# A change to a kernel

A Trainium2 kernel in raw Bass. Each change is traced through the code before it is run; then its result is given, and at the end why.

## The inputs

From the reference program:

~~~python
D_MODEL = 1024
BATCH = 1
SEQ = 1024
DEPTH = 1
DEC_BATCH = 8
DEC_SEQ = 1
PAST_LEN = 1024
PAGE_SIZE = 128
HEAD_DIM = 64
H_FOX = 6
H_SB = 6
FOX_W = H_FOX * HEAD_DIM
SB_W = H_SB * HEAD_DIM
D_LRU = D_MODEL - FOX_W - SB_W
LRU_BLOCKS = 4
LRU_BW = D_LRU // LRU_BLOCKS
LRU_C = 8.0
LRU_CONV = 4
D_FF = 2816
FFN_CONV = 3
Q_BLOCK = 128
DN_ALPHA = (2 * DEPTH) ** 0.25
DN_BETA = (8 * DEPTH) ** -0.25
LN_EPS = 1e-5
FGATE_BIAS = 3.0
IN_SIZES = (FOX_W, FOX_W, FOX_W, H_FOX, SB_W, SB_W, SB_W, D_LRU, D_LRU)
IN_SCALES = (1.0, 1.0, DN_BETA, 1.0, 1.0, 1.0, DN_BETA, 1.0, 1.0)
IN_SPLITS = tuple(int(v) for v in np.cumsum(IN_SIZES)[:-1])
kernel_name = "hybrid_fox_sb_rglru_step"
~~~

The reference program's inputs, by name, type and shape:

~~~text
x_prompt: float32 [1, 1024, 1024]
x_sample: float32 [8, 1, 1024]
cache_fox_k: float32 [1, 80, 128, 6, 64]
cache_fox_v: float32 [1, 80, 128, 6, 64]
cache_fox_logf: float32 [1, 80, 128, 6]
cache_sb_k: float32 [1, 80, 128, 6, 64]
cache_sb_v: float32 [1, 80, 128, 6, 64]
state_lru_h: float32 [1, 8, 256]
state_lru_conv: float32 [1, 8, 3, 256]
state_ffn_conv: float32 [1, 8, 2, 2816]
page_table: int32 [8, 8]
c_prompt: float32 [1, 1024]
c_sample: float32 [8, 1024]
w_ada: float32 [1, 1024, 6144]
b_ada: float32 [1, 6144]
w_in: float32 [1, 1024, 2822]
b_fgate: float32 [1, 6]
w_lru_conv: float32 [1, 4, 256]
b_lru_conv: float32 [1, 256]
w_rgate: float32 [1, 4, 64, 64]
b_rgate: float32 [1, 256]
w_igate: float32 [1, 4, 64, 64]
b_igate: float32 [1, 256]
lru_lambda: float32 [1, 256]
w_out: float32 [1, 1024, 1024]
ln1_g: float32 [1, 1024]
ln1_b: float32 [1, 1024]
w_up: float32 [1, 1024, 5632]
w_ffn_conv: float32 [1, 3, 2816]
b_ffn_conv: float32 [1, 2816]
w_down: float32 [1, 2816, 1024]
ln2_g: float32 [1, 1024]
ln2_b: float32 [1, 1024]
~~~

## The kernel

This version passes the check below. Parts that the changes do not touch are left out, as marked.

~~~python
import concourse.bass as bass
from concourse import mybir
from concourse.alu_op_type import AluOpType as ALU
from contextlib import ExitStack
F32 = mybir.dt.float32
F32R = mybir.dt.float32r
I32 = mybir.dt.int32
BF16 = mybir.dt.bfloat16
ACT = mybir.ActivationFunctionType
AX = mybir.AxisListType
ds = bass.ds
P = 128
def hybrid_step(nc, i, o):
    SEQ, D = i["x_prompt"].shape[1:]
    NB = i["x_sample"].shape[0]
    TOK = SEQ + NB
    NCH = 3
    CH = TOK // NCH
    KT = D // P
    TT = SEQ // P
    HD = i["cache_fox_k"].shape[4]
    H = i["cache_fox_k"].shape[3]
    W = H * HD
    WT = W // P
# ... lines 25 to 38 left out
    with ExitStack() as ctx:
        def sb(name, shape, dt=F32):
            return ctx.enter_context(nc.sbuf_tensor(name, shape, dt))
        def sem(name):
            return ctx.enter_context(nc.semaphore(name))
# ... lines 44 to 47 left out
        mix_scr = nc.dram_tensor("mix_scr", [2 * (W // P), P, SEQ], F32).ap()
        ps = ctx.enter_context(nc.psum_tensor("ps", [P, 8, 512], F32))
        psA, psB, psT = ps[:, 0:3], ps[:, 3:6], ps[:, 6:8]
        proj_ps = (psA, psB)
        ps_val, ps_dense = psB[:, 1], psB[:, 2]
        ident = sb("ident", [P, P])
        acts_hi = sb("acts_hi", [P, KT, TOK], F32R)
        acts_lo = sb("acts_lo", [P, KT, TOK], F32R)
# ... lines 56 to 116 left out
        qT = sbA("qT", [P, 2 * WT, SEQ])
# ... lines 118 to 148 left out
        q_flat = qT[:].rearrange("p a n -> p (a n)")
# ... lines 150 to 152 left out
        lg_out = qT[:, 2 * WT - 1, 512:512 + (TT + 1) * H].rearrange("p (t h) -> p t h", h=H)
# ... lines 154 to 205 left out
        wd_hi, wd_lo = acts_hi[:, :, 0:D], acts_lo[:, :, 0:D]
# ... lines 207 to 225 left out
        s_hs = sem("s_hs")
        s_wl = sems("s_wl", 2)
        s_whi = sem("s_whi")
        s_wlo = sem("s_wlo")
        s_pm = sem("s_pm")
        s_pe = sem("s_pe")
        s_te = sem("s_te")
        s_so = sem("s_so")
        s_sq = sem("s_sq")
        s_ko = sem("s_ko")
        s_kd = sem("s_kd")
        s_kl = sems("s_kl", NRING)
        s_ql = sems("s_ql", 2)
        s_km = sem("s_km")
        t_m = sem("t_m")
        t_e = sem("t_e")
        v_m = sem("v_m")
        v_h = sem("v_h")
        v_e = sem("v_e")
        v_l = sem("v_l")
        s_ms = sem("s_ms")
        s_mx = sem("s_mx")
        s_my = sem("s_my")
        s_tab = sem("s_tab")
        s_gw0 = sem("s_gw0")
        s_rows = sem("s_rows")
        s_vrow = sem("s_vrow")
        s_gw = sem("s_gw")
        r_d = sem("r_d")
        r_s = sem("r_s")
        s_lr = sem("s_lr")
        s_cc = sem("s_cc")
        d_d = sem("d_d")
        d_a = sem("d_a")
        g_wl = sems("g_wl", 2)
        g_wh = sem("g_wh")
        g_ws = sem("g_ws")
        g_pm = sem("g_pm")
        g_ev = sems("g_ev", 2)
        o_pm = sem("o_pm")
        o_ev = sem("o_ev")
        n_x = sems("n_x", 2)
        n_t = sem("n_t")
        n_r = sem("n_r")
# ... lines 270 to 312 left out
        NP2 = 2 * WT
        IN_TILES = [("q", 0), ("q", 1), ("q", 2), ("f", 0), ("k", 0), ("v", 0),
# ... lines 315 to 322 left out
        NIN = len(IN_TILES)
# ... lines 324 to 337 left out
        UNITS = [(t, qb, c) for t in range(NP2) for qb in range(TT)
                 for c in (range(qb // 4 + 1) if t < WT else reversed(range(qb // 4 + 1)))]
        NU = len(UNITS)
        UP = NU // NP2
        HALF_U = WT * UP
        LAG = 3
        V_LAG = 4
# ... lines 345 to 352 left out
        def closes(u):
            return u == NU - 1 or UNITS[u + 1][0:2] != UNITS[u][0:2]
# ... lines 355 to 377 left out
        LATE = 4 * UP
        LATE_SLOTS = [*range(LATE, LATE + 3), *range(LATE + 4, LATE + 13), *range(LATE + 15, LATE + 21)]
# ... lines 380 to 385 left out
        TOK_AT = {0: [("v", 0)]}
        for x in range(1, NP2):
            for kind in ("k", "v"):
                TOK_AT.setdefault(DONE_AT.get(NCH * tile_no(kind, x) + NCH - 1, -1) + 2, []).append((kind, x))
        TOK_AT.setdefault(DONE_AT[NCH * tile_no("q", 2 * WT - 1) + NCH - 1] + 2, []).append(("s", 1))
        TURN = {}
        order = [("k", 0)]
        for g in range(NU + LAG):
            if g >= LAG:
                order.append(("u", g - LAG))
            order += TOK_AT.get(g, [])
        for n, what in enumerate(order):
            TURN[what] = n
        assert max(SLOT_DENSE) == NU - 4 and at + 18 == NCH * NIN
        RED_AT = {}
        SB_K = 14
        for r in range(4, 2 * NB):
            RED_AT.setdefault(r - 4, []).append(r)
        for r in range(2 * NB):
# ... lines 405 to 411 stand in the diff
        NSET = 2 * NPG
        for n in range(NSET):
            g = V_AT + n + n // NPG
            BEFORE[g], AFTER[g] = "fv%d" % n, "sv%d" % n
        for bg in range(2):
            g = V_AT + (NPG + 1) * bg + NPG
            BEFORE[g], AFTER[g] = "fo%d" % bg, "so%d" % bg
        for t, g in enumerate((G0, G1)):
            AFTER[g], AFTER[g + 1], AFTER[g + 2] = "r%d0" % t, "r%d2" % t, "i%d1" % t
            BEFORE[g + 1], BEFORE[g + 2], BEFORE[g + 3] = "r%d1" % t, "i%d0" % t, "i%d2" % t
        assert len(AFTER) == 10 + NSET + 2 + 6 and len(BEFORE) == NSET + 2 + 6 and LATE + 4 >= V_AT + 2 * NPG + 2
        JOB = {u: u for u in range(PRE)}
        at = PRE
        for g in range(NU + V_LAG):
            for what in [BEFORE.get(g)] * (g in BEFORE) + SLOT_DENSE.get(g, []) + [AFTER.get(g)] * (g in AFTER):
                JOB[what] = at
                at += 1
        NJOB = at
        NKEYS = 4 * NB
# ... lines 431 to 436 left out
        HALVES = [u for u in range(NU) if UNITS[u][1] % 4 == 3 and closes(u)]
        LO_AT = {u + V_LAG + 1: n for n, u in enumerate(HALVES)}
        MIX_OUT = {u + V_LAG + 3: n for n, u in enumerate(HALVES[:-1])}
        def probs_of(u, hd):
            t, qb, c = UNITS[u]
            h = halves(u - c)[hd]
            return pr[:, h:h + c + 1].rearrange("p a n -> p (a n)")[:, 0:(qb + 1) * P]
        def dense_bank(u):
            return (psA[:, 2], psB[:, 2])[u % 2] if u < PRE else ps_dense
        def score_bank(u):
            return ps[:, u % 2 * 2:u % 2 * 2 + 2]
        ADA_AFTER = {1: 0, 3: 1, 5: 2, 7: 3, 9: 4, 11: 5, 13: 6, 14: 7}
        SCALE = HD ** -0.5
        BIG = 40.0
        LN_EXP = "natural_log_exp_and_others"
        DV = {}
        RV = {}
        DENSE_END = JOB[NCH * NIN - 1] + 1
        def y_bank(n):
            return (psT[:, 0:2], psB[:, 1:3])[n % 2]
        SPANS = [(0, 3 * P), (5 * P, TOK), (3 * P, 5 * P)]
        TILES = [(0, 1, 2), (5, 6, 7, TT), (3, 4)]
        ORDER = [tt for tiles in TILES for tt in tiles]
# ... lines 460 to 466 stand in the diff
        DAT = {tt: n for n, tt in enumerate(DORDER)}
        ND, LAST_Y = len(DSPANS), len(DORDER) - 2
        def tok_cols(tt):
            return slice(tt * P, tt * P + P) if tt < TT else slice(SEQ, TOK)
        def mm_bank(m):
# ... lines 472 to 482 stand in the diff
            return KT // 2 * (n // KT) + n % (KT // 2), n // (KT // 2) % 2
        block = ctx.enter_context(nc.Block())
        ADA1 = 2 * KT * P // 512
        ADA_COL = [0, 2, 1, 3, *range(4, 6 * KT * P // 512)]
        ADA_N = 6 * KT * P // 512
        assert ADA1 == 4 and ADA_N == ADA1 + 2 * WT + 2
        NSMALL = 16
        pools = (i["cache_fox_k"][0].rearrange("n t h d -> n t (h d)"),
                 i["cache_sb_k"][0].rearrange("n t h d -> n t (h d)"))
        ALPHA = 2.0 ** 0.25
        EPS = 1e-5
        NF = [sum(GROUPS[:k]) for k in range(len(GROUPS) + 1)]
        G_UP0 = [KT + 2 * NF[k] + KT * k for k in range(len(GROUPS))]
        G_DN0 = [KT + 2 * NF[k + 1] + KT * k for k in range(len(GROUPS))]
        w_out = i["w_out"][0].rearrange("(k p) n -> p k n", p=P)
        w_up = i["w_up"][0].rearrange("(k p) n -> p k n", p=P)
        w_down = i["w_down"][0].rearrange("(k p) n -> p k n", p=P)
        x_rows_d = i["x_prompt"][0].rearrange("(t p) d -> p t d", p=P)
        xs_rows_d = i["x_sample"].rearrange("b t d -> (b t) d")
# ... lines 502 to 505 left out
        def _(sp):
# ... lines 507 to 514 left out
            def w_load(n):
                if n >= 2:
                    sp.wait_ge(s_wlo, n - 1)
                cols = H if IN_TILES[n][0] == "f" else P
                sp.dma_start(w_raw[:, n % 2, :, 0:cols], w_in[:, :, in_col(n):in_col(n) + cols]).then_inc(s_wl[n % 2], 16)
# ... lines 520 to 523 left out
            for h in range(2):
                t = slice(h * TT // 2, (h + 1) * TT // 2)
# ... lines 526 to 551 left out
            def ring_free(n):
# ... lines 553 to 556 left out
                else:
                    kind, v = ring_set(n - NRING)
                    sp.wait_ge(s_pm, JOB[("fv%d", "sv%d")[kind] % v] + 1)
# ... lines 560 to 563 left out
            def k_pages(b, kind):
                j = NB * kind + b
                for half in range(2):
                    page_load(pools[kind], 2 * j + half, pages_of(b * NPG + NPG // 2 * half, 1))
                    if half == 0:
# ... lines 569 to 580 left out
            for n in range(2):
                sp.dma_start(f_scr[n], fparts[:, n]).then_inc(s_fs, 16)
            sp.wait_ge(s_fs, 32)
            sp.wait_ge(s_fz, 1)
            f_load(0)
            f_load(1)
            sp.wait_ge(s_fp, 2)
            sp.dma_start(o["p_fox_logf"][0, 0].rearrange("(t p) h -> p t h", p=P), lg_out[:, 0:TT]).then_inc(s_lo_, 16)
            sp.dma_start(o["s_fox_logf"][0, :, 0], lg_out[0:NB, TT]).then_inc(s_lo_, 16)
            for kind in range(2):
                for b in range(0 if kind else 2, NB):
                    k_pages(b, kind)
            for n in range(NSET):
                v_pages(n)
            sp.dma_start(o["s_lru_conv"][0, :, 0:2], i["state_lru_conv"][0, :, 1:3]).then_inc(s_cc, 16)
            sp.dma_start(o["s_ffn_conv"][0, :, 0:1], i["state_ffn_conv"][0, :, 1:2]).then_inc(s_cc, 16)
            def g_load(m, slot, src, nk=KT):
                sp.wait_ge(g_ws, m + 1)
                sp.dma_start(w_raw[:, slot, 0:nk], src).then_inc(g_wl[slot], 16)
# ... lines 600 to 611 stand in the diff
            for j in range(2):
                g_load(KT + j, j, w_up[:, :, j * DFF:j * DFF + P])
            sp.wait_ge(v_m, NU)
            sp.wait_ge(v_l, 2 * NP2)
            sp.dma_start(xs_hat[:, 0], xs_rows_d).then_inc(y_b, 16)
            for n, tt in enumerate(ORDER):
                if tt == TT:
                    continue
                if n >= 2:
                    sp.wait_ge(n_r, 6 * (n - 2) + 6)
                sp.dma_start(x_tile[:, n % 2], x_rows_d[:, tt]).then_inc(n_x[n % 2], 16)
            for k, gs in enumerate(GROUPS):
                with sp.Fori(1 if k == 0 else 0, gs) as f:
                    for j in range(2):
                        g_load(G_UP0[k] + 2 * f + j, j, w_up[:, :, ds((NF[k] + f) * P + j * DFF, P)])
                with sp.Fori(0, KT // 2) as t:
                    for j in range(2):
                        g_load(G_DN0[k] + 2 * t + j, j, w_down[:, NF[k]:NF[k] + gs, ds((2 * t + j) * P, P)], gs)
            sp.wait_ge(u_l, FT)
            sp.dma_start(ln2g[:], i["ln2_g"].to_broadcast([P, D])).then_inc(y_b, 16)
            sp.dma_start(ln2b[:], i["ln2_b"].to_broadcast([P, D])).then_inc(y_b, 16)
            for c in range(3):
                nf = min(8, FT - 8 * c)
                sp.wait_ge(y_f, 2 * c + 2)
                src, cols = ffn_rows[c][:, 0:nf], slice(8 * c * P, (8 * c + nf) * P)
                sp.dma_start(o["p_ffn_conv"][0, 0, :, cols].rearrange("r (f p) -> r f p", p=P), src[0:2]).then_inc(y_fs, 16)
                sp.dma_start(o["s_ffn_conv"][0, :, 1, cols].rearrange("r (f p) -> r f p", p=P), src[2:2 + NB]).then_inc(y_fs, 16)
# ... lines 639 to 657 left out
        def _(pool):
# ... lines 659 to 683 left out
            for n in range(3 * KT):
                a, b = SPANS[n // KT][0], min(SPANS[n // KT][1], SEQ)
                pool.wait_ge(n_hi, n + 1)
                nc.gpsimd.tensor_tensor(acts_lo[:, n % KT, a:b], h2_full[:, n % 2, 0:b - a], acts_hi[:, n % KT, a:b].bitcast(F32), ALU.subtract).then_inc(n_lo, 1)
# ... lines 688 to 693 left out
        def _(dve):
# ... lines 695 to 702 left out
            nc.vector.memset(psB[:, 2], 0.0)
# ... lines 704 to 718 left out
            def split(n):
                slot, cols = n % 2, H if IN_TILES[n][0] == "f" else P
                dve.wait_ge(s_wl[slot], 16 * (n // 2 + 1))
                if n >= 2:
                    dve.wait_ge(s_pm, JOB[NCH * (n - 1) - 1] + 1)
                if n < PHASES[0]:
                    V.tensor_copy(w_hi[:, slot, :, 0:cols], w_raw[:, slot, :, 0:cols]).then_inc(s_whi, 1)
                dve.wait_ge(s_whi, n + 1)
                V.tensor_tensor(w_lo[:, slot, :, 0:cols], w_raw[:, slot, :, 0:cols], w_hi[:, slot, :, 0:cols].bitcast(F32),
                                ALU.subtract).then_inc(s_wlo, 1)
            def mod_pair(fh):
                for n in range(2 * fh, 2 * fh + 2):
                    mod_evict(n, ADA_COL[n], psT[:, 1, 0:4 * NC] if fh else psB[:, n % 2, 0:4 * NC])
# ... lines 732 to 734 left out
                k = slice(KT + KT // 2 * fh, KT + KT // 2 * (fh + 1))
                nc.vector.tensor_scalar(modT[:, k], modT[:, k], 1.0, None, ALU.add).then_inc(s_one, 1)
            for fh in range(2):
                mod_pair(fh)
                for n in range(KT * fh, KT * fh + KT):
                    f, h = chunk_of(n)
                    dve.wait_ge(s_hf, n + 1)
                    nc.vector.tensor_copy(acts_hi[:, f, h * 512:h * 512 + 512], h_full[:, n % 2]).then_inc(s_hhi, 1)
                    dve.wait_ge(s_hhi, n + 1)
                    nc.vector.tensor_tensor(acts_lo[:, f, h * 512:h * 512 + 512], h_full[:, n % 2],
                                            acts_hi[:, f, h * 512:h * 512 + 512].bitcast(F32), ALU.subtract).then_inc(s_hlo, 1)
            dve.wait_ge(s_vt, 3)
            dve.wait_ge(s_one, 2)
            nc.vector.tensor_tensor(hs_full[:], psB[:, 2, 0:KT * NB].rearrange("p (k b) -> p k b", b=NB), modT[:, KT:2 * KT, 1:NC], ALU.mult).then_inc(s_hs, 1)
# ... lines 749 to 751 left out
            nc.vector.tensor_copy(acts_hi[:, :, SEQ:TOK], hs_full[:]).then_inc(s_hs, 1)
            dve.wait_ge(s_hs, 3)
            nc.vector.tensor_tensor(acts_lo[:, :, SEQ:TOK], hs_full[:], acts_hi[:, :, SEQ:TOK].bitcast(F32), ALU.subtract).then_inc(s_hs, 1)
# ... lines 755 to 758 left out
            def reduce(r):
                kind, b, half = r // (2 * NB), r // 2 % NB, r % 2
# ... lines 761 to 766 left out
                V.tensor_reduce(scores[:, kind, NPG // 2 * half:NPG // 2 * half + NPG // 2, b],
# ... lines 768 to 886 left out
            def decode_step(g):
# ... lines 888 to 894 left out
                if g == 17:
                    dve.wait_ge(s_kd, 2 * NB)
                    dve.wait_ge(s_pm, JOB["bias"] + 1)
# ... lines 898 to 908 left out
                if g == 20:
                    dve.wait_ge(s_pm, JOB["peak"] + 1)
# ... lines 911 to 918 left out
                if g == 25:
                    dve.wait_ge(s_pm, JOB["own"] + 1)
# ... lines 921 to 932 left out
                if g == SB_Z + 3:
                    dve.wait_ge(s_pm, JOB["tail"] + 1)
# ... lines 935 to 937 left out
            def take_level():
                dve.wait_ge(s_pm, JOB["level"] + 1)
# ... lines 940 to 943 left out
            def take_set(name):
                kind, n = "fs".index(name[0]), int(name[2:])
                dve.wait_ge(s_pm, JOB[name] + 1)
# ... lines 947 to 950 left out
                cols = W + 1 - kind
                acc, new = d_acc[:, kind, 0:cols], ps_dense[:, 0:cols]
# ... lines 953 to 983 left out
            def lru_step(g):
# ... lines 985 to 988 left out
                for t, at in enumerate((G0, G1)):
# ... lines 990 to 1015 left out
                for t in range(LT):
                    x = HS_BUF[t]
                    if g == NU + 1:
                        dve.wait_ge(r_s, 11)
                        rstep(V.tensor_tensor(x, x, XG_BUF[t], ALU.mult))
                    if g == NU + 2:
                        rstep(V.tensor_copy(acts_hi[:, 2 * WT + t], x))
                        rstep(V.tensor_tensor(acts_lo[:, 2 * WT + t], x, acts_hi[:, 2 * WT + t].bitcast(F32), ALU.subtract))
            def mix_low(n):
                t, qb, c = UNITS[HALVES[n]]
                half = slice(qb // 4 * 512, qb // 4 * 512 + 512)
# ... lines 1027 to 1029 left out
                hi = acts_hi[:, t, half].bitcast(F32) if last else qT[:, t, half]
                V.tensor_tensor(acts_lo[:, t, half] if last else mix_lo[:], mix_lo[:].bitcast(F32), hi, ALU.subtract).then_inc(v_l, 1)
# ... lines 1032 to 1040 left out
            for g in range(NU + V_LAG):
# ... lines 1042 to 1044 left out
                if HALF_U < g <= NU:
# ... lines 1046 to 1050 left out
                    take_scores(g)
                for n in SPLIT_AT.get(g, ()):
                    split(n)
                if 1 <= g <= HALF_U and ends(g - 1):
                    normalise(g - 1)
                if AFTER.get(g) == "level":
                    take_level()
                for r in RED_AT.get(g, ()):
                    reduce(r)
                take_after(g)
                lru_step(g)
                if g == NU - 4:
                    dve.wait_ge(s_pm, DENSE_END)
                    for m in range(2):
                        g_split(m, m, 1)
                    V.tensor_copy(acts_hi[:, 0:2 * WT, SEQ:TOK], d_out[:]).then_inc(o_l, 1)
                    dve.wait_ge(o_l, 1)
                    V.tensor_tensor(acts_lo[:, 0:2 * WT, SEQ:TOK], d_out[:], acts_hi[:, 0:2 * WT, SEQ:TOK].bitcast(F32), ALU.subtract).then_inc(o_l, 1)
            mix_low(len(HALVES) - 1)
# ... lines 1070 to 1076 stand in the diff
            for m in range(2, KT):
                split_into(m, m % 2, m // 2 + 1, wo_hi[:, m - 2], wo_lo[:, m - 2])
            k1 = slice(4 * KT, 5 * KT)
            V.tensor_tensor(ln_f[:, 0], vecT[:, A_L1G:A_L1G + KT], modT[:, k1, 0], ALU.mult)
            V.tensor_tensor(ln_f[:, 1], vecT[:, A_L1B:A_L1B + KT], modT[:, k1, 0], ALU.mult)
            V.tensor_scalar(ln_f[:, 2], vecT[:, A_L1G:A_L1G + KT], ALPHA, None, ALU.mult)
            V.tensor_scalar(ln_f[:, 3], vecT[:, A_L1B:A_L1B + KT], ALPHA, None, ALU.mult).then_inc(n_k, 1)
            dve.wait_ge(n_k, 1)
            V.tensor_tensor(ln_f[:, 1], ln_f[:, 1], modT[:, 3 * KT:4 * KT, 0], ALU.add).then_inc(n_k, 1)
            def norm_rows(n, rows, src, sem_, sq, inc0):
                st = ln_st[0:rows, n % 2]
                for c in range(2):
                    last = V.bn_stats(st[:, 6 * c:6 * c + 6], src[:, 512 * c:512 * c + 512])
                last.then_inc(sem_, 1)
                dve.wait_ge(sem_, inc0 + 1)
                V.bn_aggr(st[:, 12:14], st[:, 0:12]).then_inc(sem_, 1)
                dve.wait_ge(sem_, inc0 + 2)
                V.tensor_scalar(st[:, 14:15], st[:, 13:14], EPS, None, ALU.add).then_inc(sem_, 1)
                dve.wait_ge(sq, n + 1)
                V.reciprocal(st[:, 15:16], st[:, 14:15]).then_inc(sem_, 1)
                dve.wait_ge(sem_, inc0 + 4)
            def h2_hi(c, fs=range(KT)):
                a, b = SPANS[c][0], min(SPANS[c][1], SEQ)
                for f in fs:
                    n = c * KT + f
                    dve.wait_ge(n_h, n + 1)
                    V.tensor_copy(acts_hi[:, f, a:b], h2_full[:, n % 2, 0:b - a]).then_inc(n_hi, 1)
            def sample_gates():
                dve.wait_ge(o_ev, (SAMPLED + 1) * KT)
# ... lines 1106 to 1124 left out
                    dst = xs_hat[:, 1]
                V.tensor_scalar(dst, x, st[:, 12:13], st[:, 15:16], ALU.subtract, ALU.mult).then_inc(n_r, 1)
            def over_b(ap):
                return ap.rearrange("p (k a) -> p k a", a=1).to_broadcast([P, KT, NB])
            def sample_norm():
                dve.wait_ge(n_xs, 1)
                xs = psT[:, 0, 0:KT * NB].rearrange("p (k b) -> p k b", b=NB)
                V.tensor_tensor(hs2[:, 0], xs, over_b(vecT[:, A_L1G:A_L1G + KT]), ALU.mult).then_inc(n_s, 1)
                dve.wait_ge(n_s, 1 + 1)
                V.tensor_tensor(hs2[:, 0], hs2[:, 0], over_b(vecT[:, A_L1B:A_L1B + KT]), ALU.add).then_inc(n_s, 1)
                dve.wait_ge(n_s, 1 + 2)
                V.tensor_scalar(resT[:, :, SEQ:TOK], hs2[:, 0], ALPHA, None, ALU.mult)
                V.tensor_tensor(hs2[:, 1], hs2[:, 0], modT[:, k1, 1:NC], ALU.mult).then_inc(n_s, 1)
                dve.wait_ge(n_s, 1 + 3)
                V.tensor_tensor(hs2[:, 1], hs2[:, 1], modT[:, 3 * KT:4 * KT, 1:NC], ALU.add).then_inc(n_s, 1)
                dve.wait_ge(n_s, 1 + 4)
                V.tensor_copy(acts_hi[:, :, SEQ:TOK], hs2[:, 1]).then_inc(n_s, 1)
                dve.wait_ge(n_s, 1 + 5)
                V.tensor_tensor(acts_lo[:, :, SEQ:TOK], hs2[:, 1], acts_hi[:, :, SEQ:TOK].bitcast(F32), ALU.subtract).then_inc(n_s, 1)
# ... lines 1144 to 1159 stand in the diff
            sfc = vecT[:, A_SFC:A_SFC + NVD].rearrange("p (b k f) -> p b k f", k=2, f=FT)
            def wc(n, F):
                return vecT[:, ds(A_WFC + n * FT + F, 1)]
            def conv(k, F):
                dve.wait_ge(g_ev[0], KT // 2 * (k + 1) + F + 2)
                V.tensor_scalar(u_c[:], u_a[:], wc(2, F), vecT[:, ds(A_BFC + F, 1)], ALU.mult, ALU.add).then_inc(u_d, 1)
                dve.wait_ge(u_d, 3 * F + 1)
                for n in (1, 0):
                    d = 2 - n
                    V.scalar_tensor_tensor(out=u_c[:, d:SEQ], in0=u_a[:, 0:SEQ - d], scalar=wc(n, F), in1=u_c[:, d:SEQ], op0=ALU.mult, op1=ALU.add)
                    V.scalar_tensor_tensor(out=u_c[:, SEQ:TOK], in0=sfc[:, :, n, ds(F, 1)].rearrange("p b a -> p (b a)"), scalar=wc(n, F),
                                           in1=u_c[:, SEQ:TOK], op0=ALU.mult, op1=ALU.add).then_inc(u_d, 1)
                    if n == 1:
                        dve.wait_ge(u_d, 3 * F + 2)
            def gated(k, f, F):
                dve.wait_ge(u_g_, F + 1)
                dve.wait_ge(g_pm, G_UP0[k] + 2 * f + 4)
                V.tensor_tensor(u_g[:].rearrange("p (c n) -> p c n", c=NCH), u_g[:].rearrange("p (c n) -> p c n", c=NCH),
                                psB[:, :, 0:CH], ALU.mult).then_inc(g_ev[1], 1)
# ... lines 1179 to 1225 left out
            def down_add(c, m):
# ... lines 1227 to 1232 left out
                if c == 0:
                    V.tensor_tensor(g_tmp[:], down_bank(n)[:, SEQ - a:TOK - a], modT[:, 5 * KT + m, 1:NC], ALU.mult).then_inc(o_ev, 1)
                    dve.wait_ge(o_ev, D_AT + n + 1)
                    V.tensor_tensor(resT[:, m, SEQ:TOK], resT[:, m, SEQ:TOK], g_tmp[:], ALU.add).then_inc(u_s, 1)
                    dve.wait_ge(u_s, KT * LASTG + m + 1)
                else:
                    last.then_inc(o_ev, 1)
# ... lines 1240 to 1291 left out
        def _(act):
# ... lines 1293 to 1329 left out
            for fh in range(2):
                for n in range(2 * fh, 2 * fh + 2):
                    mod_rows(n, n % 2, psT[:, 0] if fh else psA[:, n % 2], reused=n >= 2)
# ... lines 1333 to 1339 left out
            def evict(u):
# ... lines 1341 to 1344 left out
                act.wait_ge(s_pm, JOB[u] + 1)
# ... lines 1346 to 1361 left out
                else:
                    if c == NCH - 1:
                        A.activation(smpT[:, smp_at(kind, x)], bank[:, b - a:CH], ACT.Copy)
                    if kind == "q":
                        last = A.activation(qT[:, x, a:b], bank[:, 0:b - a], ACT.Identity, scale=SCALE)
# ... lines 1367 to 1369 left out
            def query_rows(kind, bank, done, count):
                if kind:
                    act.wait_ge(s_sq, 16)
                A.activation(smp_rows[0:NB, 0:W], bank[0:NB, 0:W], ACT.Copy).then_inc(done, 1)
                act.wait_ge(done, count)
                act.dma_start(sq_scr[:, kind * W:kind * W + W], smp_rows[0:NB, 0:W]).then_inc(s_sq, 16)
            ROWS = ("kf", "vf", "ks", "vs")
            def rows_out(name):
                n = ROWS.index(name)
                act.wait_ge(s_pm, JOB[name] + 1)
# ... lines 1380 to 1385 left out
            def lru_out():
                act.wait_ge(s_pm, JOB["lru"] + 1)
                act.wait_ge(s_rows, 16 * 4)
                A.activation(lru_rows, psA[0:RWS, 1, 0:DL], ACT.Copy).then_inc(s_pe, 1)
# ... lines 1390 to 1394 left out
            def gate(name):
                g, t, c = "ri".index(name[0]), int(name[1]), int(name[2])
                act.wait_ge(s_pm, JOB[name] + 1)
                if (g, t, c) == (0, 1, 0):
                    act.wait_ge(t_m, 2 * TURN["v", NP2 - 1] + 2)
# ... lines 1400 to 1426 left out
            def lru_step(g):
# ... lines 1428 to 1432 left out
                for t, at in enumerate((G0, G1)):
# ... lines 1434 to 1442 left out
                if g == NU:
                    act.wait_ge(s_pe, DENSE_END)
                    A.activation(lru[:, 1:4:2], lru[:, 1:4:2], ACT.Gelu_apprx_tanh).then_inc(r_s, 1)
            stored = 0
            def to_tokens(kind, x):
# ... lines 1448 to 1459 left out
                for half in range(2):
                    if half:
                        act.wait_ge(t_m, n + 2)
                    A.activation(tok[:, slot, half * TT // 2:(half + 1) * TT // 2].rearrange("p t n -> p (t n)"), psT[:, half], ACT.Copy).then_inc(t_e, 1)
# ... lines 1464 to 1494 left out
            def take_values(u):
                t, qb, c = UNITS[u]
                act.wait_ge(v_m, u + 1)
                half = slice(qb // 4 * 512, qb // 4 * 512 + 512)
                hi = qT[:, t, half].bitcast(F32R) if u != HALVES[-1] else acts_hi[:, t, half]
                A.activation(hi, ps_val, ACT.Copy).then_inc(v_h, 1)
                n = HALVES.index(u)
                if n:
                    act.wait_ge(s_ms, 16 * n)
                A.activation(mix_lo[:].bitcast(F32), ps_val, ACT.Copy).then_inc(v_e, 1)
            def mix_out(n):
                t, qb, c = UNITS[HALVES[n]]
                act.wait_ge(v_l, n + 1)
                act.dma_start(mix_scr[t, :, qb // 4 * 512:qb // 4 * 512 + 512], mix_lo[:].bitcast(F32)).then_inc(s_ms, 16)
            def w_cast(n):
                act.wait_ge(s_wl[n % 2], 16 * (n // 2 + 1))
                act.wait_ge(s_pm, JOB[NCH * (n - 1) - 1] + 1)
# ... lines 1512 to 1532 left out
            for g in range(NU + V_LAG):
# ... lines 1534 to 1538 left out
                if LAG <= g < NU + LAG:
# ... lines 1540 to 1549 left out
                if HALF_U <= g < NU:
# ... lines 1551 to 1561 left out
                if g - V_LAG in HALVES:
                    take_values(g - V_LAG)
            def gate_evict(c, m):
# ... lines 1565 to 1569 left out
                A.activation(resT[:, m, a:b], out_bank(c, m)[:, 0:b - a], ACT.Identity, scale=modT[:, 2 * KT + m, 0:1]).then_inc(o_ev, 1)
            def roots(n, rows, d, q, count):
                act.wait_ge(d, count)
                A.activation(ln_st[0:rows, n % 2, 14:15], ln_st[0:rows, n % 2, 14:15], ACT.Sqrt).then_inc(q, 1)
            def root1(n):
                roots(n, P if ORDER[n] < TT else NB, n_r, n_q, 6 * n + 4)
            def h2_evict(c, f):
                a, b = SPANS[c][0], min(SPANS[c][1], SEQ)
                n = c * KT + f
                act.wait_ge(n_b, n + 1)
                bank = h2_bank(n)[:, 0:b - a]
                A.activation(resT[:, f, a:b], bank, ACT.Identity, bias=ln_f[:, 3, f:f + 1], scale=ln_f[:, 2, f:f + 1])
                if n >= 2:
                    act.wait_ge(n_lo, n - 1)
                A.activation(h2_full[:, n % 2, 0:b - a], bank, ACT.Identity, bias=ln_f[:, 1, f:f + 1], scale=ln_f[:, 0, f:f + 1]).then_inc(n_h, 1)
            act.wait_ge(s_rows, 16 * 4)
            act.wait_ge(s_lr, 16 * 4)
            for m in range(KT):
                gate_evict(0, m)
            act.wait_ge(n_k, 2)
            for c in range(1, 4):
                at = [AT[tt] for tt in TILES[c - 1]]
# ... lines 1592 to 1601 stand in the diff
                    F = NF[k] + f
                    act.wait_ge(g_pm, G_UP0[k] + 2 * f + 3)
                    act.wait_ge(u_d, 3 * F)
                    A.activation(ffn_cols[:, ds(F, 1)].rearrange("p a n -> p (a n)"), psA[:, 2, CH - NB - 2:CH], ACT.Copy)
                    A.activation(u_a[:].rearrange("p (c n) -> p c n", c=NCH), psA[:, :, 0:CH], ACT.Copy).then_inc(g_ev[0], 1)
                    act.wait_ge(u_d, 3 * F + 3)
                    act.wait_ge(u_l, F)
                    A.activation(u_g[:], u_c[:], ACT.Gelu_apprx_tanh).then_inc(u_g_, 1)
            for c in range(3):
                nf = min(8, FT - 8 * c)
                act.wait_ge(y_f, 2 * c + 1)
                A.activation(ffn_rows[c][:, 0:nf].rearrange("r f n -> r (f n)"), psA[0:2 + NB, 1:3].rearrange("p a n -> p (a n)")[:, 0:nf * P],
                             ACT.Copy).then_inc(y_f, 1)
            for n, tt in enumerate(DORDER):
                rows = P if tt < TT else NB
                roots(n, rows, y_d, y_q, 5 * n + 3 - max(0, n - LAST_Y))
                if n >= LAST_Y:
                    continue
                if n >= 3:
# ... lines 1621 to 1625 left out
        def _(pe):
# ... lines 1627 to 1631 left out
            def ada(w, dst):
                for k in range(KT):
                    g = slice(k % 4 * 32, k % 4 * 32 + 32)
# ... lines 1635 to 1662 left out
            ada(w_ada1[:, 0], psA[:, 0])
# ... lines 1664 to 1673 left out
            ada(w_ada1[:, 1], psA[:, 1])
            for n in range(2):
                pe.wait_ge(s_arow, n + 1)
                ada_turn(n, psB[:, n])
            for k in range(KT):
                last = nc.tensor.transpose(psB[:, 2, k * NB:(k + 1) * NB], xs_rows[:, k * P:(k + 1) * P], ident[0:NB, 0:NB])
# ... lines 1680 to 1690 left out
            def dense(u, ks=range(KT), ready=None):
                n, c = divmod(u, NCH)
                cols = H if IN_TILES[n][0] == "f" else P
# ... lines 1694 to 1699 left out
                for k in ks:
                    if ready is not None:
                        pe.wait_ge(s_hlo, ready[k])
                    for w, a in ((w_hi, acts_hi), (w_hi, acts_lo), (w_lo, acts_hi)):
                        last = nc.tensor.matmul(bank[0:cols, 0:CH], w[:, n % 2, k, 0:cols], a[:, k, c * CH:(c + 1) * CH],
                                                start=k == 0 and w is w_hi and a is acts_hi, stop=k == KT - 1 and w is w_lo)
                if ks[-1] == KT - 1:
                    last.then_inc(s_pm, 1)
# ... lines 1708 to 1722 left out
            def to_tokens(kind, x):
                turn_free(TURN[kind, x], 0)
                pe.wait_ge(s_pe, tile_done(*((kind, x) if kind != "s" else ("q", NP2 - 1))))
# ... lines 1726 to 1730 left out
                for half in range(2):
                    if half:
                        turn_free(TURN[kind, x], 1)
                    for q in range(TT // 2):
                        at = half * TT // 2 + q
                        last = nc.tensor.transpose(psT[:, half, q * P:q * P + P], src[:, at * P:(at + 1) * P], ident[:])
                    last.then_inc(t_m, 1)
            def scores_of(u):
# ... lines 1739 to 1748 left out
                rows, keys = slice(qb * P, qb * P + P), slice(512 * c, 512 * c + n)
                bank = score_bank(u)
                diag = ends(u)
                for hd in range(2):
                    r = slice(HD * hd, HD * hd + HD)
                    last = nc.tensor.matmul(bank[:, hd, 0:n], qT[r, t, rows], kT[r, t % 2, keys], start=True, stop=not fox and not diag)
                if fox:
                    for hd in range(2):
                        r = slice(64 * hd + 32 * (t % 2), 64 * hd + 32 * (t % 2) + 4)
# ... lines 1758 to 1775 left out
            def values(u):
# ... lines 1777 to 1785 left out
                for b in range(width(u) // P):
                    kb = 4 * c + b
                    for hd in range(2):
                        r = slice(HD * hd, HD * hd + HD)
# ... lines 1790 to 1792 left out
            def values_products(kind, n):
                bg, p = n // NPG, n % NPG
                cols = W + 1 - kind
# ... lines 1796 to 1800 left out
                for x in range(4):
                    last = nc.tensor.matmul(ps_dense[32 * x:32 * x + H, 0:cols], scores[:, kind, p, 4 * bg + x], k_page[:, at % NRING, x, 0:cols],
                                            start=True, stop=not own)
                if own:
                    for x in range(4):
                        b = 4 * bg + x
                        last = nc.tensor.matmul(ps_dense[32 * x:32 * x + H, 0:cols], d_self[:, b * H:b * H + H], smp_rows[0:NB, 0:cols],
                                                start=False, stop=True)
                return last
            def aux(name):
# ... lines 1811 to 1830 left out
                elif name == "lru":
                    pe.wait_ge(r_d, RV["scan", 1])
                    pe.wait_ge(b_z, NU - 2 - HALF_U + 1)
                    for t in range(LT):
                        last = nc.tensor.transpose(psA[0:RWS, 1, t * P:(t + 1) * P], lru_cols[:, t], ident[:])
# ... lines 1836 to 1847 left out
                last.then_inc(s_pm, 1)
# ... lines 1849 to 1869 left out
                    query_rows(0, ps_val).then_inc(s_vt, 1)
                if u == NCH * 5:
                    pe.wait_ge(s_te, 1)
                    pe.wait_ge(s_fc, 4)
                    for q in range(TT):
                        nc.tensor.transpose(ps_val[:, q * H:(q + 1) * H], lgT[:, q * P:(q + 1) * P], ident[0:H, 0:H])
                    nc.tensor.transpose(ps_val[0:NB, TT * H:TT * H + H], lgT[:, SEQ:TOK], ident[0:H, 0:H]).then_inc(s_fp, 1)
                if u == NCH * 5 + 1:
                    pe.wait_ge(s_arow, ADA_N)
                    pe.wait_ge(s_aev, ADA_N)
                    to_tokens("k", 0)
            def out_mms(c, m, ks):
                a, b = SPANS[c]
                for k in ks:
                    hi, lo = (w_hi[:, m, k], w_lo[:, m, k]) if m < 2 else (wo_hi[:, m - 2, k], wo_lo[:, m - 2, k])
                    for w, act in ((hi, acts_hi), (hi, acts_lo), (lo, acts_hi)):
                        last = nc.tensor.matmul(out_bank(c, m)[:, 0:b - a], w, act[:, k, a:b],
                                                start=k == 0 and w is hi and act is acts_hi, stop=k == KT - 1 and w is lo)
                return last
# ... lines 1889 to 1899 stand in the diff
            for g in range(NU + V_LAG):
                if LAG <= g < NU + LAG:
                    turn(g - LAG)
                if g in BEFORE:
                    aux(BEFORE[g])
                if g < NU:
                    scores_of(g)
                for kind, x in TOK_AT.get(g, ()):
                    to_tokens(kind, x)
                for u in SLOT_DENSE.get(g, ()):
                    dense(u)
                    if u == NCH * NIN - 1:
                        pe.sem_inc(g_pm, KT)
                if g >= V_LAG:
                    values(g - V_LAG)
                if g in AFTER:
                    aux(AFTER[g])
                if g in EARLY_AT:
                    out_early(g)
            pe.wait_ge(s_my, 32)
            pe.wait_ge(v_l, 2 * NP2)
            pe.wait_ge(s_pe, NJOB)
            def g_project(m, half, round_, hi, lo, nk=KT, gated_=None):
                pe.wait_ge(g_ws, m + 3)
                pe.wait_ge(g_ev[half], round_)
                for k in range(nk):
                    if k == nk - 1 and gated_ is not None:
                        pe.wait_ge(u_l, gated_)
                    for w, a in ((w_hi, hi), (w_hi, lo), (w_lo, hi)):
                        for c in range(NCH):
                            last = nc.tensor.matmul(proj_ps[half][:, c, 0:CH], w[:, half, k], a[:, k, c * CH:(c + 1) * CH],
                                                    start=k == 0 and w is w_hi and a is hi, stop=k == nk - 1 and w is w_lo)
                last.then_inc(g_pm, 1)
            def to_rows(n, tt, src):
                cols, dst = tok_cols(tt), y_bank(n)
                for f in range(KT):
                    last = nc.tensor.transpose(dst[0:cols.stop - cols.start, f // 4, f % 4 * P:f % 4 * P + P], src[:, f, cols], ident[:])
                return last
            def out_project(c, m):
                n = c * KT + m
                if c == 0:
                    pe.wait_ge(g_ws, m + 3)
                if n >= 2:
                    pe.wait_ge(o_ev, n - 1)
                out_mms(c, m, range(2 * WT - 1, KT) if (c, m) in EARLY else range(KT)).then_inc(o_pm, 1)
                if c == 2 and m < 2:
                    pe.wait_ge(o_pm, n + 1)
                    pe.sem_inc(g_pm, 1)
# ... lines 1948 to 1955 stand in the diff
                tiles = [tt for tt in TILES[c] if tt < TT]
                pe.wait_ge(n_r, 6 * (AT[tiles[-1]] + 1))
                if n >= 2:
                    pe.wait_ge(n_h, n - 1)
                for q, tt in enumerate(tiles):
                    last = nc.tensor.transpose(h2_bank(n)[:, q * P:(q + 1) * P], x_hat[:, q, f * P:(f + 1) * P], ident[:])
                last.then_inc(n_b, 1)
            for m in range(KT):
                out_project(0, m)
            def first_up(half, c, ks=range(KT), by_k=False):
                pe.wait_ge(g_ws, KT + half + 3)
                for k in ks:
                    if by_k:
                        pe.wait_ge(n_lo, 2 * KT + k + 1)
                    for w, a in ((w_hi, acts_hi), (w_hi, acts_lo), (w_lo, acts_hi)):
                        last = nc.tensor.matmul(proj_ps[half][:, c, 0:CH], w[:, half, k], a[:, k, c * CH:(c + 1) * CH],
                                                start=k == 0 and w is w_hi and a is acts_hi, stop=k == KT - 1 and w is w_lo)
                return last
            for c in range(1, 3):
# ... lines 1975 to 1980 stand in the diff
                            if c - 1 == SAMPLED:
                                pe.wait_ge(n_s, 1)
                        rows1(at[m - 1])
                    for f in H2_AT[m]:
                        h2_turn(c - 1, f)
                    if c == 2 and m == 5:
                        pe.wait_ge(n_r, 6 * (AT[TT] + 1))
# ... lines 1988 to 1993 stand in the diff
                rows1(AT[tt])
            pe.wait_ge(n_lo, KT)
            first_up(0, 0)
            first_up(1, 0)
            pe.wait_ge(n_h, 2 * KT)
            pe.wait_ge(n_lo, 2 * KT)
            pe.wait_ge(n_s, 7)
            for f in range(KT):
                h2_turn(2, f)
                for half in range(2):
                    first_up(half, 2, range(f, f + 1))
            for half in range(2):
                first_up(half, 1, by_k=half == 0).then_inc(g_pm, 1)
            pe.sem_inc(g_ev[0], KT // 2 + 1)
            pe.sem_inc(g_ev[1], KT // 2 + 1)
            for k, gs in enumerate(GROUPS):
                with pe.Fori(1 if k == 0 else 0, gs) as f:
                    for j in range(2):
                        g_project(G_UP0[k] + 2 * f + j, j, KT // 2 * (k + 1) + NF[k] + f + 1, acts_hi, acts_lo)
# ... lines 2013 to 2021 left out
            def down_mms(c, m, ks=range(gs)):
                n = c * KT + m
                cols, (a, b) = slice(m * P, (m + 1) * P), DSPANS[c]
                for k in ks:
                    hi, lo = (w_hi[:, m, k], w_lo[:, m, k]) if m < 2 else (wd_hi[:, k, cols], wd_lo[:, k, cols])
# ... lines 2027 to 2040 left out
            def down_project(c, m):
# ... lines 2042 to 2046 left out
                elif n >= 4:
                    pe.wait_ge(o_ev, D_AT + n - 3)
# ... lines 2049 to 2054 left out
            for m in range(2, KT):
                down_project(0, m)
                if m in (3, 5, 7):
# ... lines 2058 to 2060 left out
                    for f in range(8 * c, min(8 * c + 8, FT)):
                        last = nc.tensor.transpose(psA[0:2 + NB, 1 + f % 8 // 4, f % 4 * P:f % 4 * P + P], ffn_cols[:, f], ident[:])
                    last.then_inc(y_f, 1)
            for c in range(1, ND):
                at = [DAT[tt] for tt in DTILES[c - 1]]
                for m in range(KT):
                    down_project(c, m)
                    if m == 1:
                        pe.wait_ge(o_ev, D_AT + KT * c)
# ... lines 2070 to 2074 left out
            pe.wait_ge(o_ev, D_AT + KT * ND)
# ... lines 2076 to 2105 left out
~~~

## The check

Each version is built for the chip and then run in the instruction-level simulator with its race detector on. The run must end, and the outputs must be finite and agree with the reference within bounds. A version can fail by a data race, a semaphore race, a deadlock, NaN or inf, wrong values, a read of memory that it has not written, or a refusal by the build. The simulator fills memory that was never written with NaN and refuses most reads of bytes that still belong to an earlier tile.

## Change 1, to the kernel above

~~~diff
--- before.py
+++ after.py
@@ -405,7 +405,7 @@
             RED_AT.setdefault(SB_K + r, []).append(2 * NB + r)
         SB_Z = SB_K + 16
         V_AT = SB_Z + 4
-        G0, G1 = LATE + 9, LATE + 15
+        G0, G1 = LATE + 9, LATE + 17
         AFTER = {16: "bias", 18: "kf", 19: "peak", 21: "level", 24: "own", 26: "vf", SB_Z + 2: "tail",
                  LATE + 8: "ks", LATE + 13: "vs", NU - 1: "lru"}
         BEFORE = {}
@@ -460,7 +460,8 @@
         AT = {tt: n for n, tt in enumerate(ORDER)}
         SAMPLED = 1
         D_AT = 3 * KT
-        H2_AT = [(), (), (), (), (), (0, 1, 2), (3, 4, 5), (6, 7)]
+        H2_AT = [(), (), (), (), (), (0, 1), (2, 3), (4, 5)]
+        H2_NEXT = (6, 7)
         DSPANS = [(5 * P, TOK), (0, 3 * P), (3 * P, 5 * P)]
         DTILES = [(5, 6, 7, TT), (0, 1, 2), (3, 4)]
         DORDER = [tt for tiles in DTILES for tt in tiles]
@@ -472,11 +473,13 @@
             return (psA, psB)[m % 2][:, 0]
         def down_bank(n):
             return (psA[:, 0], psB[:, 0], psT[:, 0], psT[:, 1])[n % 4] if n < KT else (psA[:, 0], psB[:, 0], psA[:, 1], psA[:, 2])[n % 4]
-        EARLY = {(1, 1): psB[:, 2], (0, 0): psA[:, 0], (0, 1): psB[:, 0], (1, 0): psA[:, 2]}
+        EARLY = {(0, 1): psB[:, 2], (0, 0): psA[:, 0], (1, 1): psB[:, 0], (1, 0): psA[:, 2]}
         EARLY_K = range(2 * WT - 1)
-        EARLY_AT = {NU - 2: [(1, 1)], NU: [(0, 0), (0, 1)], NU + V_LAG - 1: [(1, 0)]}
+        EARLY_AT = {NU - 2: [(0, 1)], NU: [(0, 0), (1, 1)], NU + V_LAG - 1: [(1, 0)]}
         def out_bank(c, m):
-            return EARLY[c, m] if (c, m) in EARLY else mm_bank(m)
+            if (c, m) in EARLY:
+                return EARLY[c, m]
+            return (psA[:, 0], psB[:, 2])[m % 2] if c == 0 else mm_bank(m)
         def h2_bank(n):
             return psA[:, 1 + n % 2] if n < 2 * KT else psT[:, n % 2]
         def chunk_of(n):
@@ -600,12 +603,16 @@
             sp.wait_ge(s_wlo, NIN)
             for j in range(2):
                 g_load(j, j, w_out[:, :, j * P:j * P + P])
+            def mix_load(t0, t1, half, done):
+                cols = slice(SEQ // 2 * half, SEQ // 2 * half + SEQ // 2)
+                sp.wait_ge(s_ms, 16 * (2 * t1 - 1 + half))
+                sp.dma_start(acts_hi[:, t0:t1, cols].bitcast(F32), qT[:, t0:t1, cols]).then_inc(done, 16)
+                sp.dma_start(acts_lo[:, t0:t1, cols].bitcast(F32), mix_scr[t0:t1, :, cols].rearrange("t p n -> p t n")).then_inc(done, 16)
+            sp.wait_ge(s_pm, DENSE_END - 1)
+            mix_load(0, NP2 - 1, 0, s_mx)
             sp.wait_ge(s_pm, DENSE_END)
-            for t in range(NP2):
-                n = SEQ if t < NP2 - 1 else SEQ // 2
-                sp.wait_ge(s_ms, 16 * min(2 * t + 2, 2 * NP2 - 1))
-                sp.dma_start(acts_hi[:, t, 0:n].bitcast(F32), qT[:, t, 0:n]).then_inc(s_mx if t < NP2 - 1 else s_my, 16)
-                sp.dma_start(acts_lo[:, t, 0:n].bitcast(F32), mix_scr[t, :, 0:n]).then_inc(s_mx if t < NP2 - 1 else s_my, 16)
+            mix_load(0, NP2 - 1, 1, s_mx)
+            mix_load(NP2 - 1, NP2, 0, s_my)
             with sp.Fori(1, KT // 2) as t:
                 for j in range(2):
                     g_load(2 * t + j, j, w_out[:, :, ds((2 * t + j) * P, P)])
@@ -1070,7 +1077,7 @@
             dve.wait_ge(v_l, 2 * NP2)
             def col(ap):
                 return ap.rearrange("p a n -> p (a n)")
-            dve.wait_ge(s_mx, 16 * 2 * (NP2 - 1))
+            dve.wait_ge(s_mx, 64)
             dve.wait_ge(s_my, 32)
             dve.wait_ge(v_m, NU)
             dve.wait_ge(s_so, 16 * 4 * WT)
@@ -1144,16 +1151,17 @@
                 dve.wait_ge(n_s, 1 + 6)
             for tt in TILES[0]:
                 norm_tile(AT[tt], tt)
-            h2_hi(0)
+            h2_hi(0, range(6))
             sample_gates()
+            h2_hi(0, H2_NEXT)
             for tt in TILES[1]:
                 norm_tile(AT[tt], tt)
-            h2_hi(1, range(3))
+            h2_hi(1, range(2))
             for j in range(2):
                 g_split(KT + j, j, KT // 2 + 1)
-            h2_hi(1, range(3, 6))
+            h2_hi(1, range(2, 4))
             sample_norm()
-            h2_hi(1, range(6, KT))
+            h2_hi(1, range(4, KT))
             for tt in TILES[2]:
                 norm_tile(AT[tt], tt)
             h2_hi(2)
@@ -1592,10 +1600,15 @@
                 for m in range(KT):
                     if c < 3:
                         gate_evict(c, m)
+                    if m == 0 and c >= 2:
+                        for f in H2_NEXT:
+                            h2_evict(c - 2, f)
+                    for f in H2_AT[m]:
+                        h2_evict(c - 1, f)
                     if 2 <= m < 2 + len(at):
                         root1(at[m - 2])
-                    for f in H2_AT[m]:
-                        h2_evict(c - 1, f)
+            for f in H2_NEXT:
+                h2_evict(2, f)
             act.wait_ge(n_s, 7)
             for k, gs in enumerate(GROUPS):
                 with act.Fori(0, gs) as f:
@@ -1889,11 +1902,13 @@
             def out_early(g):
                 if g == NU - 2:
                     pe.wait_ge(s_pe, NJOB - 1)
-                    pe.wait_ge(s_mx, 16 * 2 * (NP2 - 1))
+                    pe.wait_ge(s_mx, 32)
                     pe.wait_ge(o_l, 2)
                 elif g == NU:
                     pe.wait_ge(b_z, NU - HALF_U)
                 for c, m in EARLY_AT[g]:
+                    if (c, m) == (1, 1):
+                        pe.wait_ge(s_mx, 64)
                     pe.wait_ge(g_ws, m + 3)
                     out_mms(c, m, EARLY_K)
             pe.wait_ge(s_pe, PRE)
@@ -1948,8 +1963,6 @@
             def rows1(n):
                 if n >= 2:
                     pe.wait_ge(n_r, 6 * (n - 2) + 1)
-                if n == 1:
-                    pe.wait_ge(o_ev, KT + 2)
                 to_rows(n, ORDER[n], resT).then_inc(n_t, 1)
             def h2_turn(c, f):
                 n = c * KT + f
@@ -1975,6 +1988,9 @@
                 at = [AT[tt] for tt in TILES[c - 1]]
                 for m in range(KT):
                     out_project(c, m)
+                    if m == 0 and c == 2:
+                        for f in H2_NEXT:
+                            h2_turn(0, f)
                     if 1 <= m <= len(at):
                         if m == 1:
                             pe.wait_ge(o_ev, KT * c)
@@ -1988,6 +2004,8 @@
                         for f in range(KT):
                             last = nc.tensor.transpose(psT[:, 0, f * NB:(f + 1) * NB], xs_hat[:, 1, f * P:(f + 1) * P], ident[0:NB, 0:NB])
                         last.then_inc(n_xs, 1)
+            for f in H2_NEXT:
+                h2_turn(1, f)
             pe.wait_ge(o_ev, 3 * KT)
             pe.wait_ge(n_s, 2)
             for tt in TILES[2]:
~~~

### Trace

**Step 1. The hunks in order.**
- `G1` goes from LATE + 15 to LATE + 17, which shifts the AFTER/BEFORE keys of the second gate group.
- `H2_AT` is spread thinner, and `H2_NEXT = (6, 7)` is new. It touches psA 1..2, `n_b`, `n_h`.
- `EARLY` swaps (0, 1) and (1, 1) between psB 2 and psB 0. `out_bank` for c == 0 alternates psA 0 and psB 2.
- SP: `mix_load` moves the mixed heads as half 0 for t 0..4, half 1 for t 0..4, then tile 5 half 0. It uses `s_mx`, `s_my`, `s_ms`, `s_pm`.
- DVE: the final wait on `s_mx` is 64, and the `h2_hi` calls are resplit.
- ACT: `h2_evict` of `H2_NEXT` moves one span later, and evicts come before `root1`.
- PE: `out_early` waits 32 and 64 on `s_mx`. The wait `o_ev` KT + 2 in `rows1` goes, and the `h2_turn` calls of `H2_NEXT` move.

**Step 2. Slots for G1.** W = 384, WT = 3, NP2 = 6. Each t has 4 + 8 = 12 units, so NU = 72, LATE = 48, G0 = 57, G1 = 65. AFTER gains 65, 66, 67, and BEFORE gains 66, 67, 68. Other late AFTER keys are 56, 57..59, 61 and 71, so nothing collides and the length assert holds. The last dense slot is 68. BEFORE[68] = "i12" is numbered ahead of dense(68). Only "lru" at 71 follows, so DENSE_END = NJOB - 1 stays true. The DVE and ACT sub-steps of `lru_step` are left out. Whether "lru" at 71 still follows its scan without a cycle cannot be read here.

**Step 3. Does half 0 overwrite activations still being read?** `sp.wait_ge(s_pm, DENSE_END - 1)` lets dense(NCH*NIN - 1) run on. That unit has c = 2 and reads columns 688..1031. The load writes columns 0..511 of k 0..4. The c = 1 unit, columns 344..687, has an earlier job number and is complete. No overlap arises, and half 1 waits for DENSE_END.

**Step 4. Are the sources ready?** Half 0 waits `s_ms` at 16 * (10 - 1 + 0) = 144, nine stores, the ninth being t = 4 half 0. Half 1 waits 160. Tile 5 half 0 waits 16 * 11 = 176. Each store follows `v_e` and `v_l`, and ACT writes qT before `v_h`. ACT waits for store n - 1 before refilling `mix_lo`, so only one `s_ms` store is in flight at a time. The values are right.

**Step 5. Does `s_mx` at 32 name the half 0 loads?** Each `mix_load` issues two DMAs with `.then_inc(done, 16)`. The order on SP is:
- wait DENSE_END - 1, then hi half 0 (+16), lo half 0 (+16);
- wait DENSE_END and `s_ms` 160, then hi half 1 (+16), lo half 1 (+16).

All four add to `s_mx`, and the total is 64. Store n = 9 closes at u = 59 and leaves at g = 66, so `s_ms` 160 can be met before slot 68. The only other gate for half 1 is one dense unit, which has no connection to completion of half 0. Nothing in SP waits for `s_mx` 32 between the pairs, so all four can be in flight together.

PE at g = 70 does `pe.wait_ge(s_mx, 32)` and then `out_mms(0, 1, range(5))`, which reads acts columns 0..383 of k 0..4. The Trainium skill's DMA page says that two DMAs in flight on one semaphore can fill each other's count, since the engines finish independently and completion is not FIFO per issuing engine. For instance, 16 from hi half 0, 10 from lo half 0 and 6 from hi half 1 make 32 while six engines' share of lo half 0 is missing.

**Step 6. Could another wait on PE close this?** Before the matmuls at 70 come `s_pe` NJOB - 1, `o_l` 2 and `g_ws` 4. The first two count ACT and DVE evictions and the DVE sample split. `g_ws` counts weight splits in `w_raw` slots. None follows from a half 0 load having landed. The old wait was 160, the full sum of ten DMAs, which has no such ambiguity. The waits of 64 for (1, 1) and on DVE are full sums as well, and `s_my` 32 is the full sum of its pair. Only the intermediate 32 is open.

**Step 7. Banks of the early products.** (0, 1) into psB 2 follows `s_pe` NJOB - 1, so the dense bank is empty; "lru" writes psA 1. (1, 1) holds psB 0 through span 0, and span 0 now uses only psA 0 and psB 2. (0, 2) waits `o_ev` 1 before psA 0, and (0, 3) waits 2 before psB 2. (1, 2) waits `o_ev` 9, past (0, 6). This closes.

**Step 8. The removed wait in `rows1`.** Row turn 1 writes psB 1..2. Its last earlier user is (0, 7), and `pe.wait_ge(o_ev, KT * c)` at m == 1 gives 8. The old KT + 2 guarded (1, 1) in psB 2, which has moved.

**Step 9. The shifted h2 turns.** Turns 6 and 7 of span 0 now come after out_project(2, 0), and ACT evicts them after gate_evict(2, 0). Evict 7 needs `n_lo` 6, supplied by `h2_hi(0, range(6))`. `x_hat` is rewritten only after `h2_hi(0, H2_NEXT)`, which waits `n_h` 8. At c = 2, m = 5, ACT evicts turns 8 and 9 before the root of the sample tile. They need `n_b` 10 and `n_lo` 8, and PE issues both turns before its wait on that tile, so no cycle. Evict 14 needs `n_lo` 13, which follows `sample_norm`, whose `n_xs` comes from PE at m = 5. This closes too. Span 2 runs turns 16..23 in order on both sides.

**Step 10. Weighing.** The structure of banks, slots and h2 order holds on the printed lines. The fault is the intermediate wait of 32 on a semaphore that half 1 loads also raise while half 0 is in flight. The detector is expected to report it at the PE wait as a count that different increments can meet. The consequent race on `acts_lo` is the same fault seen later. Left-out `lru_step` lines leave a small chance of a hang. Forecast: semaphore race.

Verdict before the run: it fails with a semaphore race (chance of passing: 14 in 100).

### Result

The version failed with a semaphore race.

~~~text
SemaphoreRace: PE (I-11893) waits for semaphore $148 s_mx >= 32, which can be met by SP (I-2991) (incremented it to 16), SP (I-2992) (incremented it to 32) and also by SP (I-2995) (incremented it to 48), SP (I-2996) (incremented it to 64): on hardware the wait may pass after either.
~~~

## Trying a fix

Step 5 found this: the PE wait `s_mx >= 32` counts I-2991 and I-2992, the half 0 loads, while I-2995 and I-2996, half 1, may already be raising it. SP must see 32 before issuing half 1; that needs no new semaphore and keeps the early half.

~~~diff
--- before.py
+++ after.py
@@ -612,4 +612,5 @@
             mix_load(0, NP2 - 1, 0, s_mx)
             sp.wait_ge(s_pm, DENSE_END)
+            sp.wait_ge(s_mx, 32)
             mix_load(0, NP2 - 1, 1, s_mx)
             mix_load(NP2 - 1, NP2, 0, s_my)
~~~

Both half 1 increments now come after the two that PE counts, so 32 can mean only half 0, and 64 remains the full sum. The half 0 loads need nothing that SP issues later, so the new wait closes no cycle. The remaining risk is a second fault hidden by the first, in the moved gate slots, whose `lru_step` lines are left out, or in the shifted h2 turns, which recount cleanly. Chance of passing: 83 in 100.

The patched version passed the check.

The pass confirms that ordering half 1 after half 0 removes the fault; a chip run was not made. The moved slots, banks and h2 turns passed together, none tested alone. The patch cures the fault with more order than needed: both halves no longer overlap, and SP's later loads queue behind the wait. "SP must see 32" is too strong, since half 1 on a semaphore of its own would also do.

## Why change 1 failed

The deciding rule is in the Trainium skill's DMA page: engines finish independently, so two DMAs in flight on one semaphore can fill each other's count. An increment that a wait does not count is safe when it is ordered after that wait, or after the increments that the wait counted; here it was neither. Before the change PE waited for the full sum, 160 from ten DMAs, which no partial mix can reach. By that page a chip could read stale `acts_hi` or `acts_lo`.

The trace in hindsight. The forecast was right. Step 5 decided it, and step 6 rightly found no other wait on PE that helps. Step 2 left one doubt resting on unprinted lines, whether `lru_step` still fits `G1` at LATE + 17; the patched version keeps that value, so the doubt is settled for the simulator. Its list of late AFTER keys omits those of the value sets, which end by 51 and collide with nothing. The same pass supports steps 7 to 9 on the moved banks, the removed `o_ev` wait and the shifted h2 turns, none of which the repair touches. The race on `acts_lo` in step 10 was inferred: the message names only the semaphore race, and the patched version passed without either.

To carry over. When a change makes a consumer wait for part of the DMA increments on a semaphore, check whether the later DMAs on it are issued only after that wait, or only after the earlier ones have landed. If neither holds, the earlier data needs such an order added, a wait for the full sum or a semaphore of its own.
